# A change to a kernel

A Trainium2 kernel in Tile. Each change is traced through the code before it is run; then its result is given, and at the end why.

## The inputs

From the reference program:

~~~python
D_MODEL = 1024
BATCH = 1
SEQ = 512
DEPTH = 1
N_MEM = 256
HEAD_DIM = 64
NSA_HEADS = 8
NSA_KV_HEADS = 2
NSA_GROUP = NSA_HEADS // NSA_KV_HEADS
NSA_WIDTH = NSA_HEADS * HEAD_DIM
KV_WIDTH = NSA_KV_HEADS * HEAD_DIM
RWKV_HEADS = 8
RWKV_WIDTH = RWKV_HEADS * HEAD_DIM
MIX_WIDTH = NSA_WIDTH + RWKV_WIDTH
CMP_LEN = 32
CMP_STRIDE = 16
CMP_HIDDEN = 256
SEL_BLOCK = 64
SEL_TOP = 16
WINDOW = 512
Q_BLOCK = 128
DECAY_LORA = 64
AAA_LORA = 64
GATE_LORA = 128
N_BUCKETS = 32
MAX_DISTANCE = 2048
XATTN_HEADS = 4
XATTN_HEAD = D_MODEL // XATTN_HEADS
D_FF = -(-(8 * D_MODEL) // (3 * 256)) * 256
RMS_EPS = 1e-6
LNX_EPS = 64e-5
FORCE_SCORE = 1e4
NEG_SCORE = -1e9
NSA_SIZES = (NSA_WIDTH,) + (KV_WIDTH,) * 6 + (NSA_HEADS * 3,)
RWKV_SIZES = (RWKV_WIDTH,) * 3 + (DECAY_LORA, AAA_LORA, GATE_LORA)
NSA_COLS = sum(NSA_SIZES)
RWKV_COLS = sum(RWKV_SIZES)
IN_COLS = NSA_COLS + RWKV_COLS
kernel_name = 'hybrid_nsa_rwkv7_block'
~~~

The reference program's inputs, by name, type and shape:

~~~text
x: float32 [1, 512, 1024]
mem: float32 [1, 256, 1024]
rel_bias: float32 [32, 8]
norm_f_g: float32 [1024]
norm_mix_g: float32 [1, 1024]
w_in: float32 [1, 1024, 3096]
nsa_gate_b: float32 [1, 24]
cmp_pe_k: float32 [1, 32, 64]
cmp_pe_v: float32 [1, 32, 64]
cmp_k_w1: float32 [1, 2048, 256]
cmp_k_b1: float32 [1, 256]
cmp_k_w2: float32 [1, 256, 64]
cmp_v_w1: float32 [1, 2048, 256]
cmp_v_b1: float32 [1, 256]
cmp_v_w2: float32 [1, 256, 64]
rwkv_mu: float32 [1, 1792]
rwkv_w0: float32 [1, 512]
rwkv_w_up: float32 [1, 64, 512]
rwkv_a0: float32 [1, 512]
rwkv_a_up: float32 [1, 64, 512]
rwkv_g_up: float32 [1, 128, 512]
rwkv_k_k: float32 [1, 512]
rwkv_k_a: float32 [1, 512]
rwkv_r_k: float32 [1, 8, 64]
rwkv_lnx_w: float32 [1, 512]
rwkv_lnx_b: float32 [1, 512]
w_out: float32 [1, 1024, 1024]
norm_x_g: float32 [1, 1024]
norm_mem_g: float32 [1, 1024]
w_q_x: float32 [1, 1024, 1024]
w_kv_x: float32 [1, 1024, 2048]
w_o_x: float32 [1, 1024, 1024]
norm_ffn_g: float32 [1, 1024]
w_gate: float32 [1, 1024, 2816]
w_up: float32 [1, 1024, 2816]
w_down: float32 [1, 2816, 1024]
~~~

## The kernel

This version passes the check below. Parts that the changes do not touch are left out, as marked.

~~~python
import math
from contextlib import ExitStack
import numpy as np
import concourse.bass as bass
import concourse.tile as tile
from concourse import mybir
F32 = mybir.dt.float32
F32R = mybir.dt.float32r
AF = mybir.ActivationFunctionType
ALU = mybir.AluOpType
D = 1024
T = 512
NM = 256
DFF = 2816
NF = DFF // 128
KD = D // 128
RW0 = 1304
CW = -0.5 * math.exp(-0.5)
NQ, NT, NU = 26, 10, 4
C_ID, C_TRI, C_BONE, C_CEN, C_MASK, C_VAL = 0, 128, 256, 384, 512, 640
def _constants():
    p = np.arange(128)
    same = (p[:, None] // 64) == (p[None, :] // 64)
    ident = np.eye(128)
    tri = same & (p[:, None] <= p[None, :])
    bone = same * 1.0
    cen = ident - bone / 64.0
# ... lines 28 to 31 left out
    cst = np.concatenate([ident, tri, bone, cen, mask, val], axis=1).astype(np.float32)
# ... lines 33 to 38 left out
    live = dist >= 0
    oneh[bucket[live], np.arange(640)[live]] = 1.0
    oneh[32, ~live] = 1.0
    return cst, oneh
INV_LAG, CH_LAG, SC_LAG = 28.0, 0.7, 0.4
ADJ, MUL = {}, {}
class Threads:
    def __init__(self, mark, **pools):
        self.clock, self.q, self.ev, self.n, self.mark = 0.0, [], {}, 0, mark
        self.pools = pools
    def add(self, prio, name, gen, at=0.0):
        self.q.append([prio, self.n, max(at, self.clock), None, gen, name, 0])
        self.n += 1
    def done(self, ev, lag=0.0):
        self.ev[ev] = self.clock + lag
    def fits(self, t):
        return t[3] is None or (isinstance(t[3], dict) and all(self.pools[p.upper()] >= n for p, n in t[3].items()))
    def free(self, **kw):
        for p, n in kw.items():
            self.pools[p] += n
    def run(self):
        while self.q:
            for t in self.q:
                if isinstance(t[3], str) and t[3] in self.ev:
                    t[2], t[3] = max(t[2], self.ev[t[3]]) + ADJ.get(t[5].split()[0] + ":%d" % t[6], 0.0), None
            live = [t for t in self.q if self.fits(t)]
            assert live, (self.pools, [(t[5], t[6], t[3]) for t in self.q])
            ready = [t for t in live if t[2] <= self.clock]
            if not ready:
                self.clock = min(t[2] for t in live)
                continue
            t = min(ready, key=lambda t: (t[0], t[1]))
            if t[3]:
                for p, n in t[3].items():
                    if p in self.pools:
                        self.pools[p] -= n
                t[3] = None
            self.mark(t[5] + ":%d" % t[6])
            t[6] += 1
            try:
                y = next(t[4])
            except StopIteration:
                self.q.remove(t)
                continue
            if isinstance(y, (str, dict)):
                t[3] = y
            else:
                t[2] = self.clock + y * MUL.get(t[5].split()[0], 1.0) + ADJ.get(t[5].split()[0] + ":%d" % t[6], 0.0)
def _body(ctx, tc, I, out, dbg=None, upto=99, mark=lambda s: None):
    nc = tc.nc
    V, A, G, PE = nc.vector, nc.scalar, nc.gpsimd, nc.tensor
    ps1 = bass.MemoryType.PSUM
    cp = ctx.enter_context(tc.tile_pool(name="cp", bufs=1))
    pp = ctx.enter_context(tc.tile_pool(name="pp", bufs=1))
    qp = ctx.enter_context(tc.tile_pool(name="qp", bufs=1, space=ps1))
    dp = ctx.enter_context(tc.tile_pool(name="dp", bufs=1, space=bass.MemoryType.DRAM))
    cnt = [0]
    def nm(s):
        cnt[0] += 1
        return f"{s}_{cnt[0]}"
    def mk(tag, bufs):
        def f(shape=(128, 512), dt=F32, n=tag):
            return pp.tile(list(shape), dt, tag=tag, bufs=bufs, name=nm(n))
        return f
    def mkp(tag, bufs, w=512):
        def f(shape=None, n=tag):
            return qp.tile(list(shape or (128, w)), F32, tag=tag, bufs=bufs, name=nm(n))
        return f
# ... lines 107 to 116 left out
    tS = mk("st", 12)
    pA, pB, pC, pD, pS = mkp("A", 2), mkp("B", 2), mkp("C", 1), mkp("D", 1), mkp("S", 2)
    v32 = lambda t: t.bitcast(F32)
    th = Threads(mark, Q=NQ - 7, T=NT, U=NU, K=3, S=2)
    def small(shape, n):
        return cp.tile(list(shape), F32, tag=nm(n), name=nm(n))
    def after(ins, first):
        tc.add_manual_dep(ins.ins, first.ins.name,
                          mybir.DependencyInfo(mybir.DependencyClass.NoSync, mybir.DependencyReason.DATA), reason="order")
        return ins
    last = [None]
    def pin(ins, cost):
        if last[0] is not None:
            after(ins, last[0])
        last[0] = ins
        th.clock += cost
        return ins
    def now(ins):
        return after(ins, last[0]) if last[0] is not None else ins
    def free(ap):
        n = 1
        for d in ap.shape[1:]:
            n *= d
        return n
    def mm(o, l, r, start, stop):
        m, n = free(l), free(r)
        if l.dtype == F32R:
            c = (0.055 if m <= 64 else 0.107) if n <= 128 else n * 0.000422
        elif m <= 32:
            c = 0.04
        elif m <= 64:
            c = max(0.08, n * 0.0009 + 0.02)
        else:
            c = max(0.214, n * 0.00168)
        return pin(PE.matmul(o, lhsT=l, rhs=r, start=start, stop=stop, skip_group_check=True), c)
    def tr(o, i, idn):
        return pin(PE.transpose(o, i, idn), 0.109 if i.shape[0] > 64 else 0.056)
    def D_(name, ap):
        if dbg is not None and name in dbg:
            nc.sync.dma_start(dbg[name], ap)
    def bcast(src, n, off=0, parts=128):
        return bass.AP(tensor=src.tensor, offset=src.offset + off, ap=[[0, parts], [1, n]])
    mark("params")
    def gain(n):
        g = tQ([128, 1024], n="gain")
        return g, A.dma_start(g, bcast(I[n], 1024))
    xt = [tQ([128, 1024], n="x") for _ in range(4)]
    cst = small([128, 641], "cst")
    x_load = lambda i: nc.sync.dma_start(xt[i], I["x"][0, i * 128:(i + 1) * 128, :])
    x_load(0)
    gmix, _ = gain("norm_mix_g")
    x_load(1)
    A.dma_start(cst, I["cst"])
    x_load(2)
    x_load(3)
    ident, tri = cst[:, 0:128], cst[:, 128:256]
    bones, cen, mask2 = cst[:, 256:384], cst[:, 384:512], cst[:, 512:640]
    valid0 = cst[:, 640:641]
    rows = tT([70, 128], n="rows")
    plist = [("rwkv_mu", 14), ("rwkv_k_k", 4), ("rwkv_k_a", 4), ("rwkv_r_k", 4),
             ("rwkv_a0", 4), ("rwkv_lnx_w", 4), ("rwkv_lnx_b", 4),
             ("cmp_pe_k", 16), ("cmp_pe_v", 16)]
    off = {}
    r0 = 0
    for n, k in plist:
        off[n] = r0
        r0 += k
    pcol = small([128, 70], "pcol")
    col = lambda n, k: pcol[:, off[n] + k:off[n] + k + 1]
    omu, oka, ha0, kst = small([128, 14], "omu"), small([128, 4], "oka"), small([128, 4], "ha0"), small([128, 2], "kst")
    bones_r = cp.tile([128, 128], F32R, tag="bones_r", name="bones_r")
    G.memset(kst[:, 0:1], -0.5)
    G.memset(kst[:, 1:2], 64e-5)
    mhalf = kst[:, 0:1]
    def param_loads():
        for n, k in plist:
            a = I[n][0]
            if len(a.shape) == 2:
                a = a.rearrange("a b -> (a b)")
            nc.sync.dma_start(rows[off[n]:off[n] + k, :], a.rearrange("(k p) -> k p", p=128))
        nc.sync.dma_start(aup[64:128, :], I["rwkv_a_up"][0])
        nc.sync.dma_start(wup[0:64, :], I["rwkv_w_up"][0])
        nc.sync.dma_start(wup[64:65, :], I["rwkv_w0"])
        nc.sync.dma_start(gb, bcast(I["nsa_gate_b"], 24))
    def params():
        pt = pB(n="pt")
        tr(pt[:, :70], rows, ident[:70, :70])
        V.tensor_copy(pcol, pt[:, :70])
        V.tensor_scalar(omu, pcol[:, 0:14], -1.0, 1.0, op0=ALU.mult, op1=ALU.add)
        V.tensor_scalar(oka, pcol[:, off["rwkv_k_a"]:off["rwkv_k_a"] + 4], -1.0, 1.0, op0=ALU.mult, op1=ALU.add)
        V.tensor_scalar(ha0, pcol[:, off["rwkv_a0"]:off["rwkv_a0"] + 4], 0.5, None, op0=ALU.mult)
        V.tensor_copy(bones_r, bones)
    def rstd(x):
        sq, ss = [tT(n="sq") for _ in range(2)], tS([128, 2], n="ss")
        A.activation(sq[0], x[:, 0:512], AF.Square, accum_out=ss[:, 0:1])
        V.tensor_tensor_reduce(out=sq[1], in0=x[:, 512:1024], in1=x[:, 512:1024], scale=1.0, scalar=D * 1e-6,
                               op0=ALU.mult, op1=ALU.add, accum_out=ss[:, 1:2])
        V.tensor_scalar(ss[:, 0:1], ss[:, 0:1], ss[:, 1:2], 1.0 / D, op0=ALU.add, op1=ALU.mult)
        G.tensor_tensor(ss[:, 1:2], ss[:, 0:1], mhalf, op=ALU.pow)
        return ss[:, 1:2]
    def scaled(x, g, keep):
        r = rstd(x)
        ys = []
        for h in range(2):
            hs = slice(h * 512, h * 512 + 512)
            y = tT(n="xs") if keep else x[:, hs]
            if h == 0:
                V.scalar_tensor_tensor(y, x[:, hs], r, g[:, hs], op0=ALU.mult, op1=ALU.mult)
            else:
                A.activation(y, x[:, hs], AF.Copy, scale=r)
                G.tensor_tensor(y, y, g[:, hs], op=ALU.mult)
            ys.append(y)
        return ys
    def flip(ys, dst):
        for h in range(2):
            p = pB([128, 4, 128], n="tr")
            for k in range(4):
                tr(p[:, k], ys[h][:, k * 128:(k + 1) * 128], ident)
            for z, (H, L) in enumerate(dst(h)):
                n = H.shape[1]
                split(H, L, p[:, z * n:z * n + n])
            yield 0
    def norm_tile(x, g, dst, keep):
        ys = scaled(x, g, keep)
        th.free(T=2)
        yield 4.0
        yield from flip(ys, dst)
    def split(H, L, src, eng=None):
        A.copy(H, src)
        (eng or V).tensor_sub(L, src, v32(H))
    class Feat:
        def __init__(self, *HL):
            self.HL, self.per = HL, KD // len(HL)
        def h(self, k, sl=slice(None), z=0):
            return self.HL[k // self.per][z][:, k % self.per, sl]
        def l(self, k, sl=slice(None)):
            return self.h(k, sl, 1)
        def dst(self, i):
            sl = slice(i * 128, (i + 1) * 128)
            def f(h):
                if self.per == KD:
                    return [[x[:, h * 4:h * 4 + 4, sl] for x in self.HL[0]]]
                n = len(self.HL) // 2
                return [[x[:, :, sl] for x in p] for p in self.HL[h * n:h * n + n]]
            return f
    def qpair(n):
        t = tQ([128, 2, 512], F32R, n=n)
        return t[:, 0, :], t[:, 1, :]
    def wload(parts, kt, cols, dst=None, eng=None):
        w = tW([128, kt, cols], n="w")
        for sl, c0, s in parts:
            now(nc.sync.dma_start(w[sl, :, c0:c0 + s.shape[2]], s))
        def halves():
            h, l = dst or (tH([128, kt, cols], F32R, n="wh"), tL([128, kt, cols], F32R, n="wl"))
            split(h, l, w, eng)
            return h, l
        return halves
    ALLP = slice(0, 128)
    def wcols(name, c0, n, k0=0, k1=KD):
        return I[name][0].rearrange("(k p) c -> p k c", p=128)[:, k0:k1, c0:c0 + n]
    def proj(p, W, xn, sl=slice(0, T)):
        WH, WL = W
        for k in range(KD):
            mm(p[:, sl], WH[:, k, :], xn.h(k, sl), k == 0, False)
            mm(p[:, sl], WH[:, k, :], xn.l(k, sl), False, False)
            mm(p[:, sl], WL[:, k, :], xn.h(k, sl), False, k == KD - 1)
            yield 0
    def bulk(items, then):
        todo = [i for i in items if i[0]]
        raw, W = {}, {}
        def load(n):
            if n < len(todo):
                if len(todo[n]) > 2:
                    yield todo[n][2]
                raw[n] = todo[n][0]()
        def halves(n):
            if n < len(todo):
                W[n] = raw[n]()
        yield from load(0)
        then()
        yield from load(1)
        halves(0)
        n = 0
        for ld, run, *_ in items:
            if ld:
                halves(n + 1)
                yield from load(n + 2)
                yield from run(W[n])
                n += 1
            else:
                yield from run(None)
    def feat_item(parts, xn, fin, bank=None, need=None):
        def ld():
            return wload(parts, KD, 128)
        def run(W):
            p = (bank or pA)(n="pj")
            yield from proj(p, W, xn())
            if need:
                yield need
            fin(p)
        return ld, run
    def duo(xn, ev, one, two):
        def ld():
            a, b = wload(one[0], KD, 128), wload(two[0], KD, 128)
            return lambda: [a(), b()]
        def run(W):
            p = [one[1](n="pj"), two[1](n="pj")]
            for h in range(2):
                for i in range(2):
                    yield f"{ev}{2 * h + i}"
                for z in range(2):
                    yield from proj(p[z], W[z], xn(), slice(h * 256, h * 256 + 256))
            for z, x in enumerate((one, two)):
                if len(x) > 3:
                    yield x[3]
                x[2](p[z])
        return ld, run
    xn = Feat([tX([128, KD, T], F32R, n="xn") for _ in range(2)])
    xn1 = lambda: xn
    def start():
        ys = [scaled(xt[i], gmix, False) for i in range(4)]
        yield 6.0
        for i in range(4):
            yield from flip(ys[i], xn.dst(i))
            th.done(f"xn{i}", 1.5)
            yield 1.0
        th.free(Q=5)
        params()
    def mix(p, m, o):
        tmp = tT(n="tmp")
        G.memset(tmp[:, 0:1], 0.0)
        A.activation(tmp[:, 1:512], p[:, 0:511], AF.Copy, scale=col("rwkv_mu", m))
        V.scalar_tensor_tensor(o, p, omu[:, m:m + 1], tmp, op0=ALU.mult, op1=ALU.add)
    sgd = small([128, 512], "sgd")
    lw, ld_ = tQ([128, 2, 512], n="lw"), tQ([128, 2, 512], n="ld")
    aup, wup, wdad, thd = lw[:, 0], lw[0:65, 1], ld_[:, 0], ld_[0:65, 1]
    def lora_fin(p):
        mix(p, 12, wdad)
        G.memset(thd[64:65, :], 1.0)
        A.activation(thd[0:64, :], wdad[0:64, :], AF.Tanh)
        th.done("lora", 3.0)
    def gd_fin(p):
        mix(p, 13, sgd)
        A.activation(sgd, sgd, AF.Tanh, scale=0.5)
        G.tensor_scalar(sgd, sgd, 0.5, 0.5, op0=ALU.mult, op1=ALU.add)
    AR, AM, BKt, VT, rkv = {}, {}, {}, {}, {}
    oT = {}
    WC = small([128, 4, 8], "WC")
    def bsum(x, n, al):
        H, L = al(dt=F32R, n="bh"), al(dt=F32R, n="bl")
        split(H, L, x)
        yield 2.5
        p = pS(n=n)
        mm(p, bones_r, H, True, False)
        mm(p, bones_r, L, False, True)
        yield p
    def rkv_item(j, m):
        def fin(p):
            o = tT(n="rkv")
            mix(p, 4 * m + j, o)
            rkv[j, m] = o
            th.done(f"rkv{j}{m}", 2.0)
        return feat_item([(ALLP, 0, wcols("w_in", RW0 + 512 * m + j * 128, 128))], xn1, fin, need=dict(T=1))
    ndr = dp.tile([128, 32, 32], F32, name="ndr")
    ndv = ndr.rearrange("(h e j c) s t -> h e j s c t", h=2, e=2, j=4, c=8)
    bdr = dp.tile([4, 128, 512], F32, name="bdr")
    def rwkv_pair(j):
        c8 = lambda x: x.rearrange("p (c t) -> p c t", c=8)
        yield "lora"
        if j > 0:
            yield f"pt{j - 1}"
        yield dict(T=2, s=1)
        p = pS(n="z")
        for i in range(4):
            mm(p[:, i * 128:(i + 1) * 128], thd[:, i * 128:(i + 1) * 128], wup[:, j * 128:(j + 1) * 128], True, True)
        tw = tT(n="thw")
        A.activation(tw, p, AF.Tanh, scale=0.5)
        p = pS(n="za")
        mm(p, aup[64:128, j * 128:(j + 1) * 128], wdad[64:128, :], True, True)
        av = tT(n="a")
        A.activation(av, p, AF.Tanh, bias=ha0[:, j:j + 1], scale=0.5)
        G.tensor_scalar(tw, tw, 1.0, None, op0=ALU.add)
        G.tensor_scalar(av, av, 0.5, 0.5, op0=ALU.mult, op1=ALU.add)
        yield 4.0
        yield dict(s=1)
        p = pS(n="cum")
        for i in range(4):
            mm(p[:, i * 128:(i + 1) * 128], tw[:, i * 128:(i + 1) * 128], tri, True, True)
        wi = tI([128, 8, 65], n="winc")
        G.memset(wi[:, :, 0:1], 1.0)
        A.activation(wi[:, :, 1:65], c8(p), AF.Exp, scale=CW)
        winc, wexc = wi[:, :, 1:65], wi[:, :, 0:64]
        winv = c8(tw)
        A.activation(winv, c8(p), AF.Exp, scale=-CW)
        if j == 3:
            th.free(Q=2)
# ... lines 413 to 415 left out
        yield dict(U=3)
        sq = tU(n="sq")
        A.activation(sq, k_, AF.Square, scale=col("rwkv_k_k", j))
        bs = bsum(sq, "ss", tU)
        yield next(bs)
        yield dict(T=1, Q=2, s=1)
        p = next(bs)
        th.free(U=2)
        ri = sq
        V.tensor_scalar(ri, p, 1e-24, None, op0=ALU.max)
        A.activation(ri, ri, AF.Ln)
        A.activation(ri, ri, AF.Exp, scale=-0.5)
        kk = tT(n="kk")
        V.scalar_tensor_tensor(kk, k_, col("rwkv_k_k", j), ri, op0=ALU.mult, op1=ALU.mult)
        ar = tQ([128, 8, 128], n="AR")
        bk = tQ([128, 8, 2, 64], n="BK")
        V.scalar_tensor_tensor(ar[:, :, 0:64], c8(kk), -1.0, wexc, op0=ALU.mult, op1=ALU.mult)
        V.tensor_mul(kk, kk, av)
        V.tensor_mul(bk[:, :, 0, :], c8(kk), winv)
        km = av
        V.tensor_scalar(km, av, col("rwkv_k_a", j), oka[:, j:j + 1], op0=ALU.mult, op1=ALU.add)
        V.tensor_mul(km, km, k_)
        V.tensor_mul(bk[:, :, 1, :], c8(km), winv)
        th.free(T=2, U=1)
        th.done(f"pt{j}")
        yield f"rkv{j}0"
        r_ = rkv[j, 0]
        V.tensor_mul(ar[:, :, 64:128], c8(r_), winc)
        AR[j] = ar
        t = kk
        V.scalar_tensor_tensor(t, r_, col("rwkv_r_k", j), km, op0=ALU.mult, op1=ALU.mult)
        th.free(T=2)
        yield dict(U=2)
        bs = bsum(t, "bon", tU)
        yield next(bs) + 6.0
        yield f"rkv{j}2"
        yield dict(s=1)
        p = next(bs)
        th.free(U=2)
        v_ = rkv[j, 2]
        V.tensor_mul(t, p, v_)
        now(nc.sync.dma_start(bdr[j], t))
        th.free(T=1)
        yield dict(Q=2)
        am2 = []
        for e in range(2):
            am = tQ([128, 8, 128], n="AM")
            sl = slice(e * 64, e * 64 + 64)
            for hf in range(2):
                p = pB(n="sc")
                for c in range(4):
                    cc = hf * 4 + c
                    for o in range(2):
                        mm(p[o * 64:o * 64 + 64, c * 128:(c + 1) * 128], bk[sl, cc, o ^ e, :], ar[sl, cc, :], True, True)
                V.tensor_tensor(am[:, hf * 4:hf * 4 + 4, :], p.rearrange("p (c t) -> p c t", c=4),
                                mask2.rearrange("p (o t) -> p o t", o=1).broadcast_to([128, 4, 128]), op=ALU.mult)
# ... lines 472 to 478 left out
        yield dict(Q=1)
# ... lines 480 to 483 left out
        th.free(Q=1)
        yield 4.0
        yield dict(Q=1)
# ... lines 487 to 496 left out
        th.free(Q=1)
# ... lines 498 to 508 left out
        th.free(T=1)
# ... lines 510 to 512 left out
    def inverse():
        yield dict(Q=2, U=4)
# ... lines 515 to 525 left out
        ydr = dp.tile([128, 32, 32], F32, name="ydr")
        V.tensor_copy(nb[0:64], yb[0:64].rearrange("p s t -> p t s"))
        xdr = dp.tile([64, 32, 32], F32, name="xdr")
# ... lines 529 to 531 left out
        th.free(Q=2)
# ... lines 533 to 544 left out
        LT = {}
# ... lines 546 to 575 left out
    HEADS = [(j, e, e * 64) for j in range(4) for e in range(2)]
    def chain():
        yield "vt"
        def own(q):
            p = pS([128, 2, 4, 64], n="zv")
            for c in (2 * q, 2 * q + 1):
                for j, e, o in HEADS:
                    r = slice(64 - o, 128 - o)
                    mm(p[o:o + 64, c % 2, j, :], AM[j][e][r, c, 0:64], VT[c // 4][r, c % 4, j, :], True, True)
            z = tU([128, 2, 4, 64], n="zv")
            A.copy(z, p)
            return z
        yield dict(s=1)
# ... lines 589 to 591 left out
        S = None
        for c in range(8):
# ... lines 594 to 596 left out
            if c > 0:
                for j, e, o in HEADS:
                    mm(p[o:o + 64, 0, j, :], AR[j][o:o + 64, c, 0:64], S[o:o + 64, j, :], True, True)
                Z = t1([128, 4, 64], n="Z")
                V.tensor_add(Z, p[:, 0], zv[:, c % 2])
                yield CH_LAG
            else:
                Z = zv[:, 0]
# ... lines 605 to 628 left out
            S = Sn
            yield CH_LAG
        th.done("chain", 1.0)
        th.free(Q=16, U=4)
        yield dict(Q=1)
# ... lines 634 to 664 left out
        th.free(Q=3)
# ... lines 666 to 686 left out
    KK = []
    def k_item(br):
        def fin(p):
            if br == 0:
                KK.extend(tQ([128, 2, 512], F32R, n="K") for _ in range(2))
            split(KK[0][:, br, :], KK[1][:, br, :], p)
        return feat_item([(ALLP, 0, wcols("w_in", (768, 1024)[br], 128))], xn1, fin, need=None if br else dict(Q=2))
# ... lines 694 to 696 left out
    def vg_item(k0, k1):
        def ld():
            return wload([(ALLP, 0, wcols("w_in", 896, 128, k0, k1)), (ALLP, 128, wcols("w_in", 1152, 152, k0, k1))], k1 - k0, 280)
        def run(W):
            WH, WL = W
            if k0 == 0:
                yield dict(S=2)
                vacc.extend([pA(n="vg"), pA(n="vg"), pS(n="vg"), pS(n="vg")])
            for i in range(4):
                sl = slice(i * 128, i * 128 + 128)
                o = vacc[i][:, 0:280]
                for k in range(k0, k1):
                    mm(o, xn.h(k, sl), WH[:, k - k0, :], k == 0, False)
                    mm(o, xn.h(k, sl), WL[:, k - k0, :], False, False)
                    mm(o, xn.l(k, sl), WH[:, k - k0, :], False, k == KD - 1)
                    yield 0
            if k1 == KD:
                yield dict(Q=1)
                Vt.append(tQ([128, 4, 256], n="Vt"))
                for i in range(4):
                    A.copy(Vt[0][:, i, :], vacc[i][:, 0:256])
                    V.tensor_add(gates[:, i, :], vacc[i][:, 256:280], gb)
                g2 = gates.rearrange("p a b -> p (a b)")
                V.tensor_scalar(g2, g2, -80.0, None, op0=ALU.max)
                A.activation(g2, g2, AF.Exp, scale=-1.0)
                V.tensor_scalar(g2, g2, 1.0, None, op0=ALU.add)
                V.reciprocal(g2, g2)
                th.free(S=2)
        return ld, run
    qT = {}
    def q_item(jp):
        def fin(p):
            H, L = qpair("q")
            A.activation(H, p, AF.Copy, scale=0.125)
            V.scalar_tensor_tensor(L, p, 0.125, v32(H), op0=ALU.mult, op1=ALU.subtract)
            qT[jp] = (H, L)
            th.done(f"q{jp}", 2.0)
        return feat_item([(ALLP, 0, wcols("w_in", jp * 64, 64)), (ALLP, 64, wcols("w_in", 256 + jp * 64, 64))], xn1, fin, need=dict(Q=1))
# ... lines 735 to 737 left out
        def w1():
            w = (tH, tL)[q % 2]([128, 2, 2, 256], n="w1")
            for b, n in enumerate(("cmp_k_w1", "cmp_v_w1")):
                now(nc.sync.dma_start(w[:, b], I[n][0].rearrange("(k p) c -> p k c", p=128)[:, q * 2:q * 2 + 2, :]))
            return w
        def ld():
            return w1
        def run(w):
            if q == 0:
                yield "blk0"
                yield "blk1"
                cmph.append(pD(n="cmph"))
            for k in range(2):
                kt = q * 2 + k
                for b in range(2):
                    mm(cmph[0][b * 64:b * 64 + 64, 0:256], blks[b][:, kt].rearrange("p g c -> p (g c)"),
                       w[:, b, k, :], kt == 0, kt == 15)
                yield 0
            if q == 7:
                th.free(Q=2)
                th.add(1, "compress", compress(), th.clock)
        return ld, run
    def compress():
        yield dict(T=5)
# ... lines 762 to 771 left out
        V.tensor_scalar(u, u, 0.044715, 1.0, op0=ALU.mult, op1=ALU.add)
        V.tensor_mul(u, u, hb)
        V.tensor_scalar(u, u, -50.0, None, op0=ALU.max)
        A.activation(u, u, AF.Exp, scale=-2.0 * math.sqrt(2.0 / math.pi))
        V.tensor_scalar(u, u, 1.0, None, op0=ALU.add)
# ... lines 777 to 784 left out
        Kc.extend(cp.tile([128, 64], F32R, tag=f"Kc{z}", name=f"Kc{z}") for z in range(2))
# ... lines 786 to 799 left out
        th.free(T=5)
        th.done("Kc", 1.5)
    rb = small([33, 8], "rb")
    udr = dp.tile([8, 640], F32, name="udr")
    def bias():
        yield dict(Q=2)
# ... lines 806 to 816 left out
        th.free(Q=2)
    BT, PVb = {}, {}
    def bt_load(jp):
        b = tQ([128, 2, 512], n="Bt")
        for a in range(2):
            s = udr[4 * a + jp:4 * a + jp + 1, :]
            A.dma_start(b[:, a, :], bass.AP(tensor=s.tensor, offset=s.offset, ap=[[1, 128], [1, 512]]))
        BT[jp] = b
    def unit(u):
        jp, i = u // 4, u % 4
        yield dict(T=2 if i < 2 else 4, K=1)
# ... lines 828 to 831 left out
        KH, KL = KK
# ... lines 833 to 844 left out
        ST, SW = {}, {}
# ... lines 846 to 910 left out
        for brs in ([(0, 1)] if i < 2 else [(0,), (1,)]):
            PT = yield from scores_T(brs)
# ... lines 913 to 926 left out
        th.free(K=1)
# ... lines 928 to 935 left out
    def attention():
        yield "Kc"
        for u in range(16):
            if u % 4 == 0:
                yield f"q{u // 4}"
                if u == 0:
                    yield dict(Q=1)
                    bt_load(0)
                if u < 12:
                    yield dict(Q=1)
                    bt_load(u // 4 + 1)
            th.add(2, f"attention {u}", unit(u), th.clock)
            yield f"s{u}"
# ... lines 949 to 963 left out
    def kx_item(k):
        def ld():
            return wload([(ALLP, 0, wcols("w_kv_x", k * 128, 128))], KD, 128)
        def run(W):
            yield "mn"
            p = pA(n="kx")
            WH, WL = W
            o = p[:, 0:256]
            for d in range(KD):
                h, l = mn[0].h(d), mn[0].l(d)
                mm(o, WH[:, d, :], h, d == 0, False)
                mm(o, WH[:, d, :], l, False, False)
                mm(o, WL[:, d, :], h, False, d == KD - 1)
                yield 0
            kx[k] = (kxt[0][:, k, 0, :], kxt[0][:, k, 1, :])
            split(kx[k][0], kx[k][1], o)
# ... lines 980 to 982 left out
        def ld():
            return wload([(ALLP, 0, wcols("w_kv_x", 1024 + hf * 512, 512, q * 2, q * 2 + 2))], 2, 512)
        def run(W):
            yield "mn"
            h, w = W
            if q == 0:
                vxa[hf] = [pA(n="vx") for _ in range(2)]
            for k2 in range(2):
                k = q * 2 + k2
                for i in range(2):
                    sl = slice(i * 128, i * 128 + 128)
                    xh, xl = mn[0].h(k, sl), mn[0].l(k, sl)
                    o = vxa[hf][i]
                    mm(o, xh, h[:, k2], k == 0, False)
                    mm(o, xh, w[:, k2], False, False)
                    mm(o, xl, h[:, k2], False, k == KD - 1)
                yield 0
            if q == 3:
                yield dict(Q=2)
                for i in range(2):
                    vx[i, hf] = qpair("vx")
                    split(*vx[i, hf], vxa[hf][i])
# ... lines 1005 to 1009 left out
        def ld():
            if q < 2:
                parts = [(slice(a * 64, a * 64 + 64), 0,
                          wv[a * 256 + q * 128:a * 256 + q * 128 + 128, cs].rearrange("(k d) c -> d k c", d=64)) for a in range(2)]
            else:
                parts = [(ALLP, 0, wcols("w_out", hf * 512, 512, q * 2, q * 2 + 2))]
            return wload(parts, 2, 512)
        def run(W):
            h, w = W
            if hf == 0:
                for k2 in range(2):
                    yield f"o{q * 2 + k2}"
            if q == 0:
                if hf == 1:
                    yield dict(S=2)
                acc[hf] = [b(n="acc") for b in ((pA, pA, pC, pB) if hf == 0 else (pS, pS, pD, pB))]
            for k2 in range(2):
                k = q * 2 + k2
                for i in range(4):
                    sl = slice(i * 128, i * 128 + 128)
                    o = acc[hf][i]
                    mm(o, oT[k][0][:, sl], h[:, k2], k == 0, False)
                    mm(o, oT[k][0][:, sl], w[:, k2], False, False)
                    mm(o, oT[k][1][:, sl], h[:, k2], False, k == KD - 1)
                    yield 0
            if q == 3:
                for i in range(4):
                    V.tensor_add(xr[i][:, cs], acc[hf][i], xr[i][:, cs])
                    if hf == 1:
                        D_(f"x1_{i}", xr[i])
                if hf == 1:
                    th.free(Q=8, S=2)
                    for i in range(4):
                        th.done(f"x1_{i}", 0.8 * (i + 1))
        return ld, run
    def xr_load(dep):
        for i in range(4):
            xr.append(tQ([128, 1024], n="xr"))
            after(nc.sync.dma_start(xr[i], I["x"][0, i * 128:(i + 1) * 128, :]), dep)
    def norm_all(name, f, g, ev, done):
        name.append(f)
        for i in range(4):
            def one(i=i):
                yield f"{ev}_{i}"
                yield dict(T=4)
                yield from norm_tile(xr[i], g, f.dst(i), True)
                th.free(T=2)
                th.done(f"{done}{i}", 1.5)
            th.add(1, "norm", one(), th.clock)
        th.free(Q=0)
    xn2, xq, ox = [], {}, {}
    def xq_fin(k):
        def fin(p):
            H, L = xq[k] = qpair("xq")
            A.activation(H, p, AF.Copy, scale=1.0 / 16)
            V.scalar_tensor_tensor(L, p, 1.0 / 16, v32(H), op0=ALU.mult, op1=ALU.subtract)
            if k == 1:
                th.free(Q=1)
            if k == 7:
                th.free(Q=8)
            if k % 2 == 1:
                th.add(1, "xatt", xhead(k // 2), th.clock + 2.0)
        return fin
    def xq_part(k):
        return [(ALLP, 0, wcols("w_q_x", k * 128, 128))]
    def xhead(hx):
        P4 = []
        yield dict(T=2)
# ... lines 1078 to 1098 left out
        th.free(Q=2)
        yield 2.5
        yield dict(T=4)
        PT = []
        for m in range(2):
# ... lines 1104 to 1106 left out
            H, L = tT(dt=F32R, n="xpH"), tT(dt=F32R, n="xpL")
            split(H, L, pt)
            PT.append((H, L))
        th.free(T=2)
# ... lines 1111 to 1132 left out
    def wo_item(hf, q):
        cs = slice(hf * 512, hf * 512 + 512)
        def ld():
            if hf == 1:
                dst = tuple(tQ([128, 2, 512], F32R, n="wo") for _ in range(2))
                wo1.append(dst)
            return wload([(ALLP, 0, wcols("w_o_x", hf * 512, 512, q * 2, q * 2 + 2))], 2, 512, dst if hf else None)
        def run(W):
            h, w = W
            if hf == 1 and q < 3:
                return
            if q == 0:
                acc[2] = [pA(n="acc"), pA(n="acc"), pC(n="acc"), pD(n="acc")]
            if hf == 0:
                for k2 in range(2):
                    k = q * 2 + k2
                    yield f"ox{k}"
                    for i in range(4):
                        sl = slice(i * 128, i * 128 + 128)
                        o = acc[2][i]
                        mm(o, ox[k][0][:, sl], h[:, k2], k == 0, False)
                        mm(o, ox[k][0][:, sl], w[:, k2], False, False)
                        mm(o, ox[k][1][:, sl], h[:, k2], False, k == KD - 1)
                        yield 0
                if q == 3:
                    for i in range(4):
                        V.tensor_add(xr[i][:, cs], acc[2][i], xr[i][:, cs])
                return
            for i in range(4):
                sl = slice(i * 128, i * 128 + 128)
                o = (pS if i % 2 else pB)(n="acc")
                for k in range(KD):
                    wh, wl = wo1[k // 2][0][:, k % 2], wo1[k // 2][1][:, k % 2]
                    mm(o, ox[k][0][:, sl], wh, k == 0, False)
                    mm(o, ox[k][0][:, sl], wl, False, False)
                    mm(o, ox[k][1][:, sl], wh, False, k == KD - 1)
                    yield 0
                V.tensor_add(xr[i][:, cs], o, xr[i][:, cs])
                D_(f"x2_{i}", xr[i])
                th.done(f"x2_{i}", 0.8)
            th.free(Q=16)
        return (ld, run, dict(Q=2)) if hf else (ld, run)
    xn3, hid = [], {}
    pgs = {}
    def ffn_part(f, up):
        return [(ALLP, 0, wcols("w_up" if up else "w_gate", f * 128, 128))]
    def gate_fin(f):
        return lambda p: pgs.__setitem__(f, p)
    def up_fin(f):
        def fin(p):
            pg = pgs[f]
            t = tT(n="th")
            A.activation(t, pg, AF.Tanh, scale=0.5)
            V.scalar_tensor_tensor(t, t, 1.0, pg, op0=ALU.add, op1=ALU.mult)
            V.scalar_tensor_tensor(t, t, 0.5, p, op0=ALU.mult, op1=ALU.mult)
            hid[f] = qpair("hid")
            split(*hid[f], t)
            th.done(f"hid{f}", 5.0)
            if f == 0:
                th.free(Q=1)
        return fin
    NR = 4
    wdr, gf = [], []
    def down_item(k):
        def ld():
            src = I["w_down"][0, k * 128:k * 128 + 128, :].rearrange("p (o c) -> p o c", o=1)
            dst = None
            if k >= NF - NR:
                if not wdr:
                    wdr.extend(tX([128, NR, 1024], F32R, n="wdr") for _ in range(2))
                z = k - NF + NR
                dst = (wdr[0][:, z:z + 1], wdr[1][:, z:z + 1])
            return wload([(ALLP, 0, src)], 1, 1024, dst)
        def step(o, k, i, hf, h, w):
            sl, cs = slice(i * 128, i * 128 + 128), slice(hf * 512, hf * 512 + 512)
            mm(o, hid[k][0][:, sl], h[:, cs], k == 0, False)
            mm(o, hid[k][0][:, sl], w[:, cs], False, False)
            mm(o, hid[k][1][:, sl], h[:, cs], False, k == NF - 1)
        def run(W):
            h, w = W
            if k == 0:
                acc[3] = [pA(n="acc"), pA(n="acc"), pB(n="acc"), pB(n="acc"), pS(n="acc"), pS(n="acc"), pC(n="acc"), pD(n="acc")]
                yield "hid20"
            if k < NF - NR:
                for i in range(4):
                    for hf in range(2):
                        step(acc[3][2 * i + hf], k, i, hf, h[:, 0], w[:, 0])
                        yield 0
                th.free(Q=1)
            elif k == NF - 1:
                yield "hid21"
                for i in range(4):
                    for hf in range(2):
                        for z in range(NR):
                            step(acc[3][2 * i + hf], NF - NR + z, i, hf, wdr[0][:, z], wdr[1][:, z])
                            yield 0
                        cs = slice(hf * 512, hf * 512 + 512)
                        V.tensor_add(xr[i][:, cs], acc[3][2 * i + hf], xr[i][:, cs])
                    r = rstd(xr[i])
                    for hf in range(2):
                        cs = slice(hf * 512, hf * 512 + 512)
                        V.scalar_tensor_tensor(xr[i][:, cs], xr[i][:, cs], r, gf[0][:, cs], op0=ALU.mult, op1=ALU.mult)
                        nc.sync.dma_start(out[0, i * 128:i * 128 + 128, cs], xr[i][:, cs])
        return ld, run
    def call(f, need=None):
        def run(W):
            if need:
                yield need
            f()
        return None, run
    def wait(ev):
        def run(W):
            yield ev
        return None, run
    def spawn_pair(j):
        return call(lambda: th.add(1, f"pair {j}", rwkv_pair(j), th.clock))
    dep = {}
    def note(n):
        return call(lambda: dep.__setitem__(n, last[0]))
    items = [duo(xn1, "xn", ([(ALLP, 0, wcols("w_in", RW0 + 1536, 128))], pA, lora_fin),
                 ([(ALLP, 0, wcols("w_in", RW0 + 1664, 128))], pA, gd_fin))]
    for j in (0, 1):
        items += [spawn_pair(j)] + [rkv_item(j, m) for m in (1, 0, 2)]
        if j == 0:
            items += [call(lambda: th.add(1, "bias", bias(), th.clock))]
    items += [cv_item(0), cv_item(1)]
    nq = 0
    for j in (2, 3):
        items += [spawn_pair(j)]
        for m in (1, 0, 2):
            items += [rkv_item(j, m), cmp_item(nq)]
            nq += 1
    items += [k_item(0), cmp_item(6), k_item(1), cmp_item(7)]
    items += [vg_item(0, 3), vg_item(3, 6), vg_item(6, 8)] + [q_item(jp) for jp in range(4)]
    items += [call(lambda: th.add(4, "mem", mem_load(last[0]), th.clock))]
    items += [kx_item(k) for k in range(8)] + [wait("chain")] + [vx_item(0, q) for q in range(4)]
    items += [call(lambda: xr_load(last[0]), dict(Q=4))]
    items += [wout_item(hf, q) for hf in range(2) for q in range(4)]
    def x_norm():
        g, i = gain("norm_x_g")
        after(i, last[0])
        f = Feat(*[[tQ([128, 2, T], F32R, n="xn") for _ in range(2)] for _ in range(4)])
        norm_all(xn2, f, g, "x1", "xn2")
    items += [call(x_norm, dict(Q=9))] + [vx_item(1, q) for q in range(4)]
    items += [duo(lambda: xn2[0], "xn2", (xq_part(0), pA, xq_fin(0), dict(Q=1)), (xq_part(1), pA, xq_fin(1), dict(Q=1)))] + \
        [feat_item(xq_part(k), lambda: xn2[0], xq_fin(k), need=dict(Q=1)) for k in range(2, 8)] + [wo_item(0, q) for q in range(4)] + [wo_item(1, q) for q in range(4)]
    def f_norm():
        g, i = gain("norm_ffn_g")
        after(i, last[0])
        f = Feat([tX([128, KD, T], F32R, n="xn") for _ in range(2)])
        norm_all(xn3, f, g, "x2", "xn3")
    k = len(items) - 1
    items.insert(k, call(f_norm, dict(Q=1)))
    def gf_load():
        g, i = gain("norm_f_g")
        after(i, last[0])
        gf.append(g)
    fx = lambda: xn3[0]
    items += [duo(fx, "xn3", (ffn_part(0, 0), pA, gate_fin(0)), (ffn_part(0, 1), pC, up_fin(0), dict(Q=1)))]
    for f in range(1, NF):
        items += [feat_item(ffn_part(f, 0), fx, gate_fin(f)), feat_item(ffn_part(f, 1), fx, up_fin(f), (pC, pD)[f % 2], dict(Q=1))]
    items += [down_item(k) for k in range(2)] + [call(gf_load, dict(Q=1))] + [down_item(k) for k in range(2, NF)]
    th.add(0, "start", start())
    th.add(3, "bulk", bulk(items, param_loads))
    th.add(2, "att", attention())
    th.run()
_INS = ['x', 'mem', 'rel_bias', 'norm_f_g', 'norm_mix_g', 'w_in', 'nsa_gate_b', 'cmp_pe_k', 'cmp_pe_v',
        'cmp_k_w1', 'cmp_k_b1', 'cmp_k_w2', 'cmp_v_w1', 'cmp_v_b1', 'cmp_v_w2',
        'rwkv_mu', 'rwkv_w0', 'rwkv_w_up', 'rwkv_a0', 'rwkv_a_up', 'rwkv_g_up',
        'rwkv_k_k', 'rwkv_k_a', 'rwkv_r_k', 'rwkv_lnx_w', 'rwkv_lnx_b', 'w_out',
        'norm_x_g', 'norm_mem_g', 'w_q_x', 'w_kv_x', 'w_o_x',
        'norm_ffn_g', 'w_gate', 'w_up', 'w_down']
def kernel(**inputs):
    import concourse.bacc as _bacc
    from concourse.bass_utils import run_bass_kernel_spmd as _run
    nc = _bacc.Bacc("TRN2", target_bir_lowering=False, num_devices=1)
    cst, oneh = _constants()
    given = {n: np.ascontiguousarray(inputs[n]) for n in _INS}
    given["cst"], given["oneh"] = cst, oneh
    arrays, args = {}, {}
    for name, a in given.items():
        arrays[f"in_{name}_dram"] = a
        args[name] = nc.dram_tensor(f"in_{name}_dram", a.shape, mybir.dt.from_np(a.dtype), kind="ExternalInput").ap()
    out = nc.dram_tensor("out_0_dram", (1, T, D), F32, kind="ExternalOutput").ap()
# ... lines 1317 to 1322 left out
~~~

## The check

Each version is built for the chip and then run in the instruction-level simulator with its race detector on. The run must end, and the outputs must be finite and agree with the reference within bounds. A version can fail by a data race, a semaphore race, a deadlock, NaN or inf, wrong values, a read of memory that it has not written, or a refusal by the build. The simulator fills memory that was never written with NaN and refuses most reads of bytes that still belong to an earlier tile. Tile gives a tile its slot at its first write; tiles of one tag take their slots in the order in which the code first writes them, while other ready work may be reordered; a deadlock over slots is found when the kernel is built.

## Change 1, to the kernel above

~~~diff
--- before.py
+++ after.py
@@ -157,21 +157,13 @@
     def bcast(src, n, off=0, parts=128):
         return bass.AP(tensor=src.tensor, offset=src.offset + off, ap=[[0, parts], [1, n]])
     mark("params")
-    def gain(n):
+    def gain(n, eng=A):
         g = tQ([128, 1024], n="gain")
-        return g, A.dma_start(g, bcast(I[n], 1024))
+        return g, eng.dma_start(g, bcast(I[n], 1024))
     xt = [tQ([128, 1024], n="x") for _ in range(4)]
-    cst = small([128, 641], "cst")
-    x_load = lambda i: nc.sync.dma_start(xt[i], I["x"][0, i * 128:(i + 1) * 128, :])
-    x_load(0)
-    gmix, _ = gain("norm_mix_g")
-    x_load(1)
-    A.dma_start(cst, I["cst"])
-    x_load(2)
-    x_load(3)
-    ident, tri = cst[:, 0:128], cst[:, 128:256]
-    bones, cen, mask2 = cst[:, 256:384], cst[:, 384:512], cst[:, 512:640]
-    valid0 = cst[:, 640:641]
+    ident, cst = small([128, 128], "ident"), small([128, 513], "cst")
+    tri, bones, cen, mask2 = (cst[:, i * 128:i * 128 + 128] for i in range(4))
+    valid0 = cst[:, 512:513]
     rows = tT([70, 128], n="rows")
     plist = [("rwkv_mu", 14), ("rwkv_k_k", 4), ("rwkv_k_a", 4), ("rwkv_r_k", 4),
              ("rwkv_a0", 4), ("rwkv_lnx_w", 4), ("rwkv_lnx_b", 4),
@@ -188,7 +180,10 @@
     G.memset(kst[:, 0:1], -0.5)
     G.memset(kst[:, 1:2], 64e-5)
     mhalf = kst[:, 0:1]
+    def x_load(i):
+        nc.sync.dma_start(xt[i], I["x"][0, i * 128:(i + 1) * 128, :])
     def param_loads():
+        nc.sync.dma_start(cst, I["cst"][:, 128:641])
         for n, k in plist:
             a = I[n][0]
             if len(a.shape) == 2:
@@ -208,42 +203,62 @@
         V.tensor_copy(bones_r, bones)
     def rstd(x):
         sq, ss = [tT(n="sq") for _ in range(2)], tS([128, 2], n="ss")
-        A.activation(sq[0], x[:, 0:512], AF.Square, accum_out=ss[:, 0:1])
-        V.tensor_tensor_reduce(out=sq[1], in0=x[:, 512:1024], in1=x[:, 512:1024], scale=1.0, scalar=D * 1e-6,
-                               op0=ALU.mult, op1=ALU.add, accum_out=ss[:, 1:2])
-        V.tensor_scalar(ss[:, 0:1], ss[:, 0:1], ss[:, 1:2], 1.0 / D, op0=ALU.add, op1=ALU.mult)
+        seq(A, A.activation(sq[0], x[:, 0:512], AF.Square, accum_out=ss[:, 0:1]))
+        seq(V, V.tensor_tensor_reduce(out=sq[1], in0=x[:, 512:1024], in1=x[:, 512:1024], scale=1.0, scalar=D * 1e-6,
+                                      op0=ALU.mult, op1=ALU.add, accum_out=ss[:, 1:2]))
+        seq(V, V.tensor_scalar(ss[:, 0:1], ss[:, 0:1], ss[:, 1:2], 1.0 / D, op0=ALU.add, op1=ALU.mult))
         G.tensor_tensor(ss[:, 1:2], ss[:, 0:1], mhalf, op=ALU.pow)
         return ss[:, 1:2]
-    def scaled(x, g, keep):
-        r = rstd(x)
+    def scaled(x, g, keep, r=None):
+        r = r or rstd(x)
         ys = []
         for h in range(2):
             hs = slice(h * 512, h * 512 + 512)
             y = tT(n="xs") if keep else x[:, hs]
             if h == 0:
-                V.scalar_tensor_tensor(y, x[:, hs], r, g[:, hs], op0=ALU.mult, op1=ALU.mult)
+                seq(V, V.scalar_tensor_tensor(y, x[:, hs], r, g[:, hs], op0=ALU.mult, op1=ALU.mult))
             else:
-                A.activation(y, x[:, hs], AF.Copy, scale=r)
+                seq(A, A.activation(y, x[:, hs], AF.Copy, scale=r))
                 G.tensor_tensor(y, y, g[:, hs], op=ALU.mult)
             ys.append(y)
         return ys
+    def flip_half(ys, dst, h):
+        p = pB([128, 4, 128], n="tr")
+        for k in range(4):
+            tr(p[:, k], ys[h][:, k * 128:(k + 1) * 128], ident)
+        for z, (H, L) in enumerate(dst(h)):
+            n = H.shape[1]
+            split(H, L, p[:, z * n:z * n + n])
     def flip(ys, dst):
         for h in range(2):
-            p = pB([128, 4, 128], n="tr")
-            for k in range(4):
-                tr(p[:, k], ys[h][:, k * 128:(k + 1) * 128], ident)
-            for z, (H, L) in enumerate(dst(h)):
-                n = H.shape[1]
-                split(H, L, p[:, z * n:z * n + n])
+            flip_half(ys, dst, h)
             yield 0
     def norm_tile(x, g, dst, keep):
         ys = scaled(x, g, keep)
         th.free(T=2)
         yield 4.0
         yield from flip(ys, dst)
+    order = {}
+    def seq(e, ins):
+        if order.get("on"):
+            if e in order:
+                after(ins, order[e])
+            order[e] = ins
+    def ordered(strand):
+        while True:
+            order["on"] = True
+            try:
+                y = next(strand)
+            except StopIteration:
+                return
+            finally:
+                order["on"] = False
+            yield y
     def split(H, L, src, eng=None):
-        A.copy(H, src)
-        (eng or V).tensor_sub(L, src, v32(H))
+        seq(A, A.copy(H, src))
+        i = (eng or V).tensor_sub(L, src, v32(H))
+        if not eng:
+            seq(V, i)
     class Feat:
         def __init__(self, *HL):
             self.HL, self.per = HL, KD // len(HL)
@@ -262,11 +277,11 @@
     def qpair(n):
         t = tQ([128, 2, 512], F32R, n=n)
         return t[:, 0, :], t[:, 1, :]
-    def wload(parts, kt, cols, dst=None, eng=None):
+    def wload(parts, kt, cols, dst=None):
         w = tW([128, kt, cols], n="w")
         for sl, c0, s in parts:
             now(nc.sync.dma_start(w[sl, :, c0:c0 + s.shape[2]], s))
-        def halves():
+        def halves(eng=None):
             h, l = dst or (tH([128, kt, cols], F32R, n="wh"), tL([128, kt, cols], F32R, n="wl"))
             split(h, l, w, eng)
             return h, l
@@ -281,7 +296,7 @@
             mm(p[:, sl], WH[:, k, :], xn.l(k, sl), False, False)
             mm(p[:, sl], WL[:, k, :], xn.h(k, sl), False, k == KD - 1)
             yield 0
-    def bulk(items, then):
+    def bulk(items, first):
         todo = [i for i in items if i[0]]
         raw, W = {}, {}
         def load(n):
@@ -292,10 +307,9 @@
         def halves(n):
             if n < len(todo):
                 W[n] = raw[n]()
-        yield from load(0)
-        then()
+        W[0] = first
+        yield "xn0"
         yield from load(1)
-        halves(0)
         n = 0
         for ld, run, *_ in items:
             if ld:
@@ -333,13 +347,49 @@
         return ld, run
     xn = Feat([tX([128, KD, T], F32R, n="xn") for _ in range(2)])
     xn1 = lambda: xn
+    W0 = []
     def start():
-        ys = [scaled(xt[i], gmix, False) for i in range(4)]
+        x_load(0)
+        gmix, _ = gain("norm_mix_g", nc.sync)
+        nc.sync.dma_start(ident, I["cst"][:, 0:128])
+        x_load(1)
+        w = [wload(x, KD, 128) for x in W0]
+        W0.clear()
+        x_load(2)
+        x_load(3)
+        param_loads()
+        r, ys = {}, {}
+        def norm(i):
+            ys[i] = scaled(xt[i], gmix, False, r[i])
+        turn = lambda i, h: flip_half(ys[i], xn.dst(i), h)
+        r[0] = rstd(xt[0])
+        norm(0)
+        r[1] = rstd(xt[1])
         yield 6.0
-        for i in range(4):
-            yield from flip(ys[i], xn.dst(i))
-            th.done(f"xn{i}", 1.5)
-            yield 1.0
+        turn(0, 0)
+        norm(1)
+        yield 1.0
+        turn(0, 1)
+        yield 1.0
+        turn(1, 0)
+        W0.append(w[0]())
+        turn(1, 1)
+        W0.append(w[1](G))
+        th.done("xn0", 1.5)
+        th.done("xn1", 1.5)
+        r[2] = rstd(xt[2])
+        norm(2)
+        r[3] = rstd(xt[3])
+        yield 3.0
+        turn(2, 0)
+        norm(3)
+        yield 0.5
+        turn(2, 1)
+        th.done("xn2", 1.0)
+        yield 1.0
+        turn(3, 0)
+        turn(3, 1)
+        th.done("xn3", 1.0)
         th.free(Q=5)
         params()
     def mix(p, m, o):
@@ -1292,8 +1342,9 @@
     for f in range(1, NF):
         items += [feat_item(ffn_part(f, 0), fx, gate_fin(f)), feat_item(ffn_part(f, 1), fx, up_fin(f), (pC, pD)[f % 2], dict(Q=1))]
     items += [down_item(k) for k in range(2)] + [call(gf_load, dict(Q=1))] + [down_item(k) for k in range(2, NF)]
-    th.add(0, "start", start())
-    th.add(3, "bulk", bulk(items, param_loads))
+    W0.extend([(ALLP, 0, wcols("w_in", RW0 + c, 128))] for c in (1536, 1664))
+    th.add(0, "start", ordered(start()))
+    th.add(3, "bulk", bulk(items, W0))
     th.add(2, "att", attention())
     th.run()
 _INS = ['x', 'mem', 'rel_bias', 'norm_f_g', 'norm_mix_g', 'w_in', 'nsa_gate_b', 'cmp_pe_k', 'cmp_pe_v',
~~~

### Trace

1. The diff, hunk by hunk.
 - `gain` takes an engine, default `A`. `cst` [128,641] splits into `ident` [128,128] and `cst` [128,513], with `tri`, `bones`, `cen`, `mask2` and `valid0` re-sliced. The early loads are removed.
 - `x_load` becomes a def, and `param_loads` also loads `cst`.
 - `rstd`, `scaled` and `split` call a new `seq`. `scaled` takes `r`, and `flip_half` is cut out of `flip`. `order`, `seq` and `ordered` are new.
 - `wload` loses `eng`, while `halves` gains it.
 - `bulk` takes `first`, waits for `"xn0"`, and no longer performs `load(0)`, `then()` or `halves(0)`.
 - `W0` and a rewritten `start` interleave loads, norms and transposes (tags for x/gain, T, st, B, W, H, L).
 - The tail fills `W0` and wraps `start` in `ordered`.

2. Constants. The concatenation is `[ident, tri, bone, cen, mask, val]`. The new `cst` receives `I["cst"][:, 128:641]`, which is 513 columns. `tri` is at 0, `bones` at 128, `cen` at 256 and `mask2` at 384 (original 128, 256, 384, 512), with `valid0` at 512 (original 640). All agree with C_TRI to C_VAL. Space in bytes per partition: 2564 before, 512 + 2052 = 2564 now, so there is no growth apart from possible padding of a few bytes. `_constants` is partly left out, but its concatenation line is printed. Any left-out line that indexes `cst` directly cannot be checked.

3. Who writes `ident` and `cst` before their first read? Tile follows dependencies in trace order, so a read traced before the write would be a read of memory not yet written. `start` is added first with priority 0, and `bulk` first yields `"xn0"`. The first step of `start` traces `nc.sync.dma_start(ident, ...)` and `param_loads()` before any `turn`. `bones` is first read in `params()`, and `tri` in a pair after `"lora"`. `bias` and the pairs are spawned by bulk items behind the duo. All reads come after the writes.

4. The parameter columns. `mix` reads `pcol` and `omu`. The duo calls `lora_fin` only after waiting for `xn3`. In `start`, `th.done("xn3",1.0)`, `th.free(Q=5)` and `params()` stand in one generator step with no yield between them, so `params` is traced before bulk can resume. `rows`, `aup`, `wup` and `gb` are loaded in the first step. Closed by the missing yield.

5. Is `W0` right when bulk uses it? The tail's `W0.extend(... for c in (1536, 1664))` puts in two one-element lists. `start` makes `w` from them, clears `W0`, and appends `w[0]()` and `w[1](G)`, each an `(h, l)` pair. `bulk` holds the same list object: `W[0] = first`. `"xn0"` is marked only after both appends. The duo's `run` takes `W[z]` for z = 0, 1 and `proj` unpacks `WH, WL = W`. The columns RW0+1536 and RW0+1664 match the duo's own, in the order lora then gd.

6. Bulk's indices by hand. `todo[0]` is the duo, already loaded. After `"xn0"`, `load(1)` loads `rkv_item(0,1)`. First item: `halves(1)`, `load(2)`, `run(W[0])`, n becomes 1. The next loading item does `halves(2)`, `load(3)`, `run(W[1])`. At the last, `load(n)` and `halves(n)` return when `n >= len(todo)`. No weight is skipped or loaded twice: the duo's `ld` is never called, and `start` does its work.

7. Norm and transpose order. `r[0]`, norm(0), `r[1]`; turn(0,0), norm(1), turn(0,1); turn(1,0), `w[0]()`, turn(1,1), `w[1](G)`; `r[2]`, norm(2), `r[3]`; turn(2,0), norm(3), turn(2,1); turn(3,0), turn(3,1). Every `ys[i]` exists before `turn(i,·)` and every `r[i]` before `norm(i)`. The in-place scaling of `xt[i]` follows both reads in `rstd`. `flip_half` keeps the body of the old loop, and `dst(h)` gives one `(H, L)` with n = 4, so `p[:, 0:4]` is split whole. `done("xn0")` and `done("xn1")` follow all four turns of tiles 0 and 1; `xn2` and `xn3` follow theirs. Duo half 0 reads columns 0 to 255 after xn0 and xn1, half 1 the rest after xn2 and xn3.

8. `r = r or rstd(x)`: with an access pattern for `r`, this keeps `r` if the object is truthy. A [128,1] view is not None and nothing shown makes it false. Were it false, `rstd(x)` would be repeated on still unscaled data: norm(i) calls it before scaling, so values would stay right and only work would be added.

9. Does `seq` close a cycle? `order` is keyed by `A` and `V`, and `after(ins, order[e])` points each instruction at an earlier one on the same engine. `ordered` sets `on` only during `next(strand)` and its `finally` clears it before yielding, so bulk's and pairs' splits are not chained. Each edge runs backward in code order, so a cycle needs a slot whose release comes later in code than its first write.

10. Slots. T (10): `rows` first, then four pairs of `sq`, making 9 tiles, and no other T user is traced before `params` releases `rows`. Nothing blocks. st (12): four `ss`. B (2 banks): each `tr` tile is released by its split's two reads, and turn k+2 needs turn k, earlier in code. x/gain: the first writes are xt0, gmix, xt1, xt2, xt3, then `lw` by the parameter loads, and 7 are set aside by `Q=NQ - 7`. `free(Q=5)` comes after the last transpose of the x tiles is traced.

11. Tags W, H, L: their depths stand in left-out lines. W gets w0 and w1 in `start`, whose splits are traced before bulk's `load(1)`; formerly three loads preceded the first split, so demand falls. H and L get two each, then a third from `halves(1)`. If that third must wait for the duo's reads, those depend on matmuls pinned after earlier-traced transposes. The remaining transposes of `start` do not need the third tile, and its unchained copy does not stand in the `order` chain. The duo traces `halves(1)` before its matmuls, so could the third tile block ACT's queue ahead of turn(2,0)? Slots are granted before an instruction is placed and other ready work may pass, so the copy stays unplaced. No cycle closes.

12. PE order. `pin` chains transposes and matmuls in trace order. A duo matmul of half 0 may stand before turn(2,0); it needs only xn columns 0 to 255 and W0, all traced earlier. A transpose of tile 2 needs x2, V, A and G work that does not depend on later matmuls. Closed.

13. New operand legality. `G` in `w[1](G)` executes `tensor_sub(L, w, v32(H))` on three SBUF tiles; the Trainium skill's PSUM page forbids GpSimd only PSUM operands. Each core handles its own partitions of a result that ACT wrote, and the cross-engine wait is Tile's. `seq(V, i)` is skipped when `eng` is given, so no V chain contains a G instruction. The gain load moved to `nc.sync` is a plain broadcast read of DRAM, legal there.

14. Removing `eng` from `wload`: every printed caller passes at most `dst`. The calls in `cv_item` are left out and cannot be judged. `then` is gone, and `bulk(items, W0)` matches the new signature.

15. PSUM and races: no new bank use. A tiles serve the duo and B tiles the transposes. The cross-engine handoffs in `start` run through tiles, and the new manual edges only add order.

16. Weighing. No printed line gives a fault. The riskiest new access is the duo's read of `W0` halves made in another strand, closed by `th.done("xn0", 1.5)` standing after both appends. Next is the chain over slots, closed by its edges all pointing backward in code order. Remaining doubt lies in left-out callers and tag depths. The forecast is a pass.

Verdict before the run: it passes the check (chance of passing: 87 in 100).

### Result

The version passed the check.

## Why change 1 passed

A near version deadlocked:

~~~text
DeadlockException: Deadlock detected!
Tile winc_126_619 (needed by I-620, InstMemset from kernel.py::449) is waiting for a slot of tag 'WI' of pool 'pp' (bufs=1); all of that tag's slots are held by winc_87_421.
Tile wh_60_194 (needed by I-196, InstTensorCopy from kernel.py::248) is waiting for a slot of tag 'WH' of pool 'pp' (bufs=2); all of that tag's slots are held by wh_48_160, wh_51_171.
If the tiles on a line above must be live at the same time, raise bufs= for their tag or give some of them another tag.
  line 1361, in kernel: with tile.TileContext(nc) as tc:
~~~

From that version to this one:

~~~diff
--- before.py
+++ after.py
@@ -245,4 +245,14 @@
                 after(ins, order[e])
             order[e] = ins
+    def ordered(strand):
+        while True:
+            order["on"] = True
+            try:
+                y = next(strand)
+            except StopIteration:
+                return
+            finally:
+                order["on"] = False
+            yield y
     def split(H, L, src, eng=None):
         seq(A, A.copy(H, src))
@@ -340,5 +350,4 @@
     W0 = []
     def start():
-        order["on"] = True
         x_load(0)
         gmix, _ = gain("norm_mix_g", nc.sync)
@@ -383,6 +392,4 @@
         th.done("xn3", 1.0)
         th.free(Q=5)
-        order.clear()
-        yield 0
         params()
     def mix(p, m, o):
@@ -1337,5 +1344,5 @@
     items += [down_item(k) for k in range(2)] + [call(gf_load, dict(Q=1))] + [down_item(k) for k in range(2, NF)]
     W0.extend([(ALLP, 0, wcols("w_in", RW0 + c, 128))] for c in (1536, 1664))
-    th.add(0, "start", start())
+    th.add(0, "start", ordered(start()))
     th.add(3, "bulk", bulk(items, W0))
     th.add(2, "att", attention())
~~~

The change could most easily break where `start` is suspended at `yield 3.0`. `th.done("xn0", 1.5)` lets `bulk` resume there and trace `halves(1)`, whose `split` runs `A.copy` into a third `wh` tile. The message gives that tag `bufs=2`, and the duo holds both slots until its matmuls have read them. The duo's second half needs columns 256 to 511 of `xn`, which `turn(2, ...)` and `turn(3, ...)` still have to write.

In the near version `order["on"] = True` stayed set across the yields, so `bulk`'s copy entered `order[A]` and the next `A.copy` of `turn(2, 0)` was made to follow it. That closes a ring: the copy waits for a slot, the slot for the duo's matmuls, the matmuls for `xn`, and `xn` for that copy. The message names the slot half: `wh_60_194`, needed by I-196, waits on `wh_48_160` and `wh_51_171`. The chain half is read from the code. The `winc_126_619` line is likely downstream.

Here `ordered` sets the flag only around `next(strand)`, and `order["on"] = False` in `finally` runs before `yield y`. `bulk`'s copy gets no edge, so later copies of `start` may pass it. The deciding rule comes from code and message: a manual edge must not put an instruction behind one that waits for a slot its own result helps to free.

On a chip. No chip run of this version is shown, and a pass in the simulator leaves that open.

The trace in hindsight. No step's forecast proved false, but step 16's ground for closing the chain over slots is too weak: in the near version, too, every edge of `order` pointed backward in code order, and it deadlocked. Steps 9 and 11 decided it: step 9 saw that `finally` clears the flag before yielding, and step 11 followed the third `wh` tile and asked whether its copy could block `turn(2,0)`. Step 11 had no printed depth for W, H and L; the message now gives 2 for `WH`. The result settles that doubt, and the callers and `cst` reads in left-out lines that steps 2 and 14 could not check, as far as the simulator goes. Recounted and right: 2564 = 512 + 2052 bytes, 9 T tiles, 7 Q slots set aside, three weight loads before the first split formerly.

To carry over. When manual order edges are recorded by a shared flag in generator strands, check whether the flag is still set at a yield: an instruction of another strand that waits for a slot may join the chain ahead of the work that frees the slot.
